# A change to a kernel

A Trainium2 kernel in Tile for eight cores. Each change is traced through the code before it is run; then its result is given, and at the end why.

## The inputs

From the reference program:

~~~python
D_MODEL = 1024
BATCH = 1
SEQ = 1024
DEPTH = 1
CHUNK = 64
QBLK = 128
N_MEM = 256
HEAD_DIM = 64
FOX_HEADS = 8
FOX_W = FOX_HEADS * HEAD_DIM
SWA_HEADS = 8
SWA_KV_HEADS = 2
SWA_Q_W = SWA_HEADS * HEAD_DIM
SWA_KV_W = SWA_KV_HEADS * HEAD_DIM
WINDOW = 128
WINDOW_CHUNKS = WINDOW // CHUNK
MEM_HEADS = 4
MEM_HEAD_DIM = 128
MEM_W = MEM_HEADS * MEM_HEAD_DIM
N_BRANCH = 3
ROPE_THETA = 10000.0
D_FF = ((8 * D_MODEL + 3 * 256 - 1) // (3 * 256)) * 256
EPS = 1e-6
IN_SPLITS = (FOX_W, FOX_W, FOX_W, FOX_HEADS, SWA_Q_W, SWA_KV_W, SWA_KV_W, MEM_W, N_BRANCH * D_MODEL)
D_IN = sum(IN_SPLITS)
kernel_name = 'hybrid_fox_swa_memxattn_gated_block'
_drawn_inputs = setup_float32
def setup_float32(seed: int = 0) -> dict:
    key = jax.random.key(0)
    ks = jax.random.split(key, 20)
    f32 = jnp.float32
    def nrm(k, shape, fan_in):
        return jax.random.normal(k, shape, f32) * (fan_in ** -0.5)
    def gain(k, dim):
        return 1.0 + 0.05 * jax.random.normal(k, (DEPTH, dim), f32)
    return {
        'x': jax.random.normal(ks[0], (BATCH, SEQ, D_MODEL), f32),
        'mem': jax.random.normal(ks[1], (BATCH, N_MEM, D_MODEL), f32),
        'g_mix_pre': gain(ks[2], D_MODEL),
        'g_mix_post': gain(ks[3], D_MODEL),
        'w_in': nrm(ks[4], (DEPTH, D_MODEL, D_IN), D_MODEL),
        'b_fgate': 3.0 + 0.5 * jax.random.normal(ks[5], (DEPTH, FOX_HEADS), f32),
        'b_branch': 0.02 * jax.random.normal(ks[6], (DEPTH, N_BRANCH * D_MODEL), f32),
        'sinks': 0.5 * jax.random.normal(ks[7], (DEPTH, SWA_HEADS), f32),
        'g_mem': gain(ks[8], D_MODEL),
        'w_mem_kv': nrm(ks[9], (DEPTH, D_MODEL, 2 * MEM_W), D_MODEL),
        'w_o_fox': nrm(ks[10], (DEPTH, FOX_W, D_MODEL), FOX_W),
        'w_o_swa': nrm(ks[11], (DEPTH, SWA_Q_W, D_MODEL), SWA_Q_W),
        'w_o_mem': nrm(ks[12], (DEPTH, MEM_W, D_MODEL), MEM_W),
        'w_out': nrm(ks[13], (DEPTH, D_MODEL, D_MODEL), D_MODEL),
        'g_ffn_pre': gain(ks[14], D_MODEL),
        'g_ffn_post': gain(ks[15], D_MODEL),
        'w_ffn_in': nrm(ks[16], (DEPTH, D_MODEL, 2 * D_FF), D_MODEL),
        'w_ffn_out': nrm(ks[17], (DEPTH, D_FF, D_MODEL), D_FF),
    }
def setup_float32(seed=0):
    import zlib
    import numpy as np
    out = dict(_drawn_inputs(seed))
    spreads = {}
    factors = {'b_branch': 8.0, 'sinks': 64.0, 'g_mem': 2.951}
    for name, (base, spread) in spreads.items():
        noise = np.random.default_rng([zlib.crc32(name.encode()), seed]).standard_normal(out[name].shape)
        drawn = base * np.exp(spread * noise) if base else spread * noise
        out[name] = __import__('jax').numpy.asarray(drawn.astype(out[name].dtype))
    for name, factor in factors.items():
        out[name] = (out[name] * factor).astype(out[name].dtype)
    return out
def setup_inputs():
    return {k: jnp.asarray(v).astype(jnp.bfloat16) for k, v in setup_float32(0).items()}
~~~

## The kernel

This version passes the check below. Lines that stand in the diff are not repeated here, as marked.

~~~python
import numpy as np
import ml_dtypes
import concourse.bass as bass
from concourse import mybir
from concourse.kernels.custom_comms.operand import get_peer_info
from concourse.libnrt import PhysicalAddress, logical_to_physical_core_id
bf = mybir.dt.bfloat16
f32 = mybir.dt.float32
A = mybir.ActivationFunctionType
OP = mybir.AluOpType
X = mybir.AxisListType.X
DATA = mybir.DependencyInfo(mybir.DependencyClass.Sync, mybir.DependencyReason.DATA)
G8 = [list(range(8))]
D, S, M, FF = 1024, 1024, 256, 2816
NEG = -1e30
O_FQ, O_FK, O_FV, O_FL, O_SQ, O_SK, O_SV, O_MQ, O_GL = 0, 512, 1024, 1536, 1544, 2056, 2184, 2312, 2824
def input_shard_spec():
    return {"x": (None, ("core_a", "core_b", "hbm"), None)}
def _consts():
    b = np.zeros((128, 512), np.float32)
    b[:, 0:128] = np.eye(128)
    q = np.arange(128)
    b[:, 128:256] = np.where(q[None, :] <= q[:, None], 0.0, NEG)
    b[:, 256:384] = np.where(q[:, None] <= q[None, :], 0.0, NEG)
    for o in (0, 64):
        for i in range(32):
            b[o + 32 + i, 384 + o + i] = -1.0
            b[o + i, 384 + o + 32 + i] = 1.0
    inv = np.float32(10000.0) ** (-np.arange(32, dtype=np.float32) / np.float32(32))
    ang = np.arange(S, dtype=np.float32)[None, :] * inv[:, None].astype(np.float32)
    cs = np.concatenate([np.tile(np.cos(ang), (4, 1)), np.tile(np.sin(ang), (4, 1))], axis=1)
    t = np.zeros((128, 256), np.float32)
    t[:, 0:128] = (q[:, None] <= q[None, :]).astype(np.float32)
    t[:, 128:256] = 1.0
    return b.astype(ml_dtypes.bfloat16), cs.astype(ml_dtypes.bfloat16), t
def kernel(tc, ins, outs):
    nc = tc.nc
    PE, V, ACT, POOL, SP = nc.tensor, nc.vector, nc.scalar, nc.gpsimd, nc.sync
    out = outs[0][0]
    w_in = ins["w_in"][0].rearrange("(k p) c -> p k c", p=128)
    w_mkv = ins["w_mem_kv"][0].rearrange("(k p) c -> p k c", p=128)
    w_out_d = ins["w_out"][0].rearrange("(k p) c -> p k c", p=128)
    w_fi_d = ins["w_ffn_in"][0].rearrange("(k p) c -> p k c", p=128)
    w_fo_d = ins["w_ffn_out"][0].rearrange("(j p) c -> p j c", p=128)
    x_d, mem_d = ins["x"][0], ins["mem"][0]
    cb_np, cs_np, tri_np = _consts()
    cb_d, cs_d, tri_d = nc.inline_tensor(cb_np, "cb"), nc.inline_tensor(cs_np, "cs"), nc.inline_tensor(tri_np, "tri")
    pid = nc.partition_id()
    P = tc.sbuf_pool(name="persist", bufs=1)
    pp = P.__enter__()
    PS = tc.psum_pool(name="psum", bufs=1)
    ps = PS.__enter__()
# ... lines 53 to 65 stand in the diff
    wp = W.__enter__()
    def wt(name, shape, dt=bf):
        return wp.tile(list(shape), dt, name=name, tag=name)
    recv_a = wt("recv_a", [128, 8, 128])
    recv_m = wt("recv_m", [128, 8, 128])
# ... lines 71 to 85 stand in the diff
        return ep.tile(list(shape), dt, name=name, tag=name)
    mb_ = [et(f"memx{b}", [128, D]) for b in range(2)]
    xs_ = [et(f"xs{b}", [128, D]) for b in range(3)]
    junk = [et(f"junk{b}", [128, D]) for b in range(2)]
    wB, wA, cs = et("wB", [128, 8, 128]), et("wA", [128, 8, 128]), et("cs", [128, 2048])
    rA, rB = et("rA", [128, S]), et("rB", [128, S])
    wV, tri = et("wV", [128, 8, 130]), et("tri", [128, 256], f32)
    fq, fk, vf = et("fq", [128, S]), et("fk", [128, S]), et("vf", [128, 8, 65])
    pfs = [et(f"pf{i}", [128, S]) for i in range(3)]
    pTs = [et(f"pT{i}", [128, 8, 128]) for i in range(3)]
    oof, send_f = et("oof", [128, 8, 64]), et("send_f", [64, 8, 128])
    sq, sk, skx = et("sq", [128, S]), et("sk", [128, S]), et("skx", [128, S])
    vs, vsx = et("vs", [128, 8, 65]), et("vsx", [128, 8, 65])
    pw, pwT, oos = et("pw", [128, 8, 128]), et("pwT", [128, 8, 128]), et("oos", [128, 8, 128])
    send_s = et("send_s", [128, 8, 128])
    wMK, wMV, wMQ = et("wMK", [128, 8, 128]), et("wMV", [128, 8, 128]), et("wMQ", [128, 8, 128])
    memT, kmT, vm = et("memT", [128, 8, M]), et("kmT", [128, M]), et("vm", [128, 2, 129])
    mqT, pmq, pm = et("mqT", [128, 512]), et("pmq", [128, 4, M]), et("pm", [128, 2, 4, 128])
    om, send_m = et("om", [128, 4, 128]), et("send_m", [128, 8, 128])
    hs = et("hs", [128, 4, 2, 128])
    hT = [et(f"hT{c}", [128, 8, 2, 128]) for c in range(4)]
    wG, bg, bg32 = et("wG", [128, 8, 384]), et("bg", [128, 3]), et("bg32", [128, 3], f32)
    gz = [et(f"gz{i}", [128, S]) for i in range(3)]
    CC = tc.collective(replica_groups=G8, shared_outs=[t[:] for t in hT] + [recv_a[:], recv_m[:], recv_g[:]], sems=10)
    cc = CC.__enter__()
    *s_h, s_fox, s_swa, s_mem, s_g0, s_g1, s_g2 = cc.sems
    s_gate = (s_g0, s_g1, s_g2)
    kvh, mh, qhalf = pid // 4, pid // 2, pid % 2
    def load_g(i, n):
        SP.dma_start(out=gvec[:, i, :], in_=ins[n][0].rearrange("(k p) -> p k", p=128))
        V.tensor_copy(gv32[:, i, :], gvec[:, i, :])
    SP.dma_start(out=x_own[:], in_=x_d)
    ACT.dma_start(out=cb[:], in_=cb_d[:, :])
    load_g(0, "g_mix_pre")
    for o, c in ((0, O_FQ), (64, O_FK)):
        SP.dma_start(out=wB[:, :, o:o + 64], in_=w_in[:, :, bass.ds(pid * 64 + c, 64)])
    SP.dma_start(out=wA[:, :, 0:64], in_=w_in[:, :, bass.ds(pid * 64 + O_SQ, 64)])
    SP.dma_start(out=wA[:, :, 64:128], in_=w_in[:, :, bass.ds(kvh * 64 + O_SK, 64)])
    POOL.memset(fq[64:67, :], 1.0)
    for t in (vf, vs, vsx):
# ... lines 126 to 135 stand in the diff
    V.tensor_tensor(ms[:], ms2_[:, 0:1], ms2_[:, 1:2], op=OP.add)
    rstd(ms[:], r[:], 1, "x")
    for c in range(2):
        V.tensor_scalar(xs_[0][:, 512 * c:512 * c + 512], x_own[:, 512 * c:512 * c + 512], r[:], None, op0=OP.mult)
    i_h = []
    for c in range(4):
        if c % 2 == 0:
            tp = bank("po"[c // 2], "tp", (128, 4, 128), bf)
        for kk in range(2):
            k = 2 * c + kk
            PE.transpose(tp[:, k % 4, :], xs_[0][:, k * 128:(k + 1) * 128], ident)
        for kk in range(2):
            k = 2 * c + kk
            if k % 2 == 0:
                V.tensor_scalar(hs[:, c, kk, :], tp[:, k % 4, :], gv32[:, 0, k:k + 1], None, op0=OP.mult)
            else:
                ACT.activation(hs[:, c, kk, :], tp[:, k % 4, :], A.Copy, scale=gv32[:, 0, k:k + 1])
        i_h.append(cc.remote_dma_broadcast_einops(hT[c][:], hs[:, c], remote_sem=s_h[c], repeat="R p k f -> S p R k f"))
    for c in range(4):
        cc.wait_inc(s_h[c], i_h[c], acquire=[hT[c][:]])
    def hcols(k, h):
        return hT[k // 2][:, 4 * h:4 * h + 4, k % 2, :]
    first = SP.dma_start(out=wV[:, :, 0:64], in_=w_in[:, :, bass.ds(pid * 64 + O_FV, 64)])
    tc.add_manual_dep(first.ins, cc.last_trigger.ins.name, DATA, reason="sends first")
    with tc.issue_after(first.ins):
        SP.dma_start(out=wV[:, :, 64:128], in_=w_in[:, :, bass.ds(kvh * 64 + O_SV, 64)])
        SP.dma_start(out=wV[:, :, 128:129], in_=w_in[:, :, bass.ds(pid + O_FL, 1)])
        SP.dma_start(out=small[:, 0:1], in_=ins["b_fgate"][0, bass.ds(pid, 1)].partition_broadcast(128))
        SP.dma_start(out=small[:, 1:2], in_=ins["sinks"][0, bass.ds(pid, 1)].partition_broadcast(128))
        for b in range(2):
            SP.dma_start(out=mb_[b][:], in_=mem_d[b * 128:(b + 1) * 128, :])
        load_g(1, "g_mem")
        SP.dma_start(out=cs[:], in_=cs_d[:, :])
        SP.dma_start(out=tri[:], in_=tri_d[:, :])
        SP.dma_start(out=wMK[:], in_=w_mkv[:, :, bass.ds(mh * 128, 128)])
        SP.dma_start(out=wMV[:], in_=w_mkv[:, :, bass.ds(mh * 128 + 512, 128)])
        SP.dma_start(out=wG[:], in_=w_in[:, :, bass.ds(pid * 384 + O_GL, 384)])
        SP.dma_start(out=bg[:], in_=ins["b_branch"][0, bass.ds(pid * 384, 384)].rearrange("(i p) -> p i", p=128))
        SP.dma_start(out=wMQ[:], in_=w_in[:, :, bass.ds(mh * 128 + O_MQ, 128)])
        w_fs, w_m, w_o = wt("w_fs", [128, 8, D]), wt("w_m", [128, 4, D]), wt("w_o", [128, 8, D])
        for h in range(2):
            sl = slice(h * 512, h * 512 + 512)
            SP.dma_start(out=w_fs[0:64, :, sl], in_=ins["w_o_fox"][0].rearrange("(r p) c -> p r c", p=64)[:, :, sl])
# ... lines 179 to 210 stand in the diff
            w, h = (wB, wB, wA, wA)[j], j % 2
            for k in range(2 * c, 2 * c + 2):
                PE.matmul(pqk[j][:], w[:, k, :], hcols(k, h), start=k == 0, stop=k == 7)
    for h in range(2):
        sl = slice(h * 512, h * 512 + 512)
        ACT.activation(fq[0:64, sl], pqk[h][0:64, :], A.Copy, scale=0.125)
        V.tensor_copy(fk[0:64, sl], pqk[h][64:128, :])
    fl = et("fl", [128, 8], f32)
    for g in ((0, 1, 2), (3, 4, 5), (6, 7)):
        n, t0 = len(g), g[0]
        pv = bank("psb"[t0 // 3], "pv", (128, 3, 129))
        for i, t in enumerate(g):
            for k in range(8):
                PE.matmul(pv[:, i, :], hT[k // 2][:, t, k % 2, :], wV[:, k, 0:129], start=k == 0, stop=k == 7)
        V.tensor_scalar(fl[:, t0:t0 + n], pv[:, 0:n, 128], sm32[:, 0:1], None, op0=OP.add)
        V.tensor_copy(vf[:, t0:t0 + n, 0:64], pv[:, 0:n, 0:64])
        ACT.copy(vs[:, t0:t0 + n, 0:64], pv[:, 0:n, 64:128])
    na, ee, ll, lf = (et(n, [128, 8], f32) for n in ("na", "ee", "ll", "lf"))
    V.scalar_tensor_tensor(na[:], fl[:], -1.0, fl[:], op0=OP.mult, op1=OP.min)
    ACT.activation(ee[:], na[:], A.Exp)
    ACT.activation(ll[:], ee[:], A.Ln, bias=1.0)
    V.scalar_tensor_tensor(lf[:], fl[:], 0.0, ll[:], op0=OP.min, op1=OP.subtract)
    pc = bank("p", "pc", (128, 8))
    PE.matmul(pc[:], tri[:, 0:128], lf[:], start=True, stop=False)
    for j in range(1, 8):
        PE.matmul(pc[:, j:8], tri[:, 128:256], lf[:, 0:8 - j], start=False, stop=j == 7)
    ncum, r1, r2 = (et(n, [128, 8], f32) for n in ("ncum", "r1", "r2"))
    ext = et("ext", [128, 8, 3])
    V.tensor_scalar(ncum[:], pc[:], -1.0, None, op0=OP.mult)
    V.tensor_copy(ext[:, :, 0], ncum[:])
    V.tensor_tensor(r1[:], ncum[:], ext[:, :, 0], op=OP.subtract)
    V.tensor_copy(ext[:, :, 1], r1[:])
    V.tensor_tensor(r2[:], r1[:], ext[:, :, 1], op=OP.subtract)
    V.tensor_copy(ext[:, :, 2], r2[:])
    px = bank("p", "px", (128, 8, 128), bf)
# ... lines 246 to 251 stand in the diff
        V.tensor_tensor(rB[:, sl], pqk[2 + h][:], cs[:, 1024 + h * 512:1536 + h * 512], op=OP.mult)
        for o, dst in ((0, sq), (64, sk)):
            pr = bank("bm"[o // 64], "pr")
            PE.matmul(pr[0:64, :], ident[:, o:o + 64], rA[:, sl], start=True, stop=False)
            PE.matmul(pr[0:64, :], perm[:, o:o + 64], rB[:, sl], start=False, stop=True)
            if o == 0:
                ACT.activation(dst[0:64, sl], pr[0:64, :], A.Copy, scale=0.125)
            else:
                ACT.copy(dst[0:64, sl], pr[0:64, :])
    sk4 = sk[0:64, :].rearrange("p (n c) -> p n c", c=128)
    skx4 = skx[0:64, :].rearrange("p (n c) -> p n c", c=128)
    POOL.tensor_copy(skx4[:, :, 0:64], sk4[:, :, 0:64])
    POOL.tensor_copy(skx4[:, 1:8, 64:128], sk4[:, 0:7, 64:128])
    POOL.tensor_copy(skx4[:, 0:1, 64:128], sk4[:, 0:1, 0:64])
    POOL.tensor_copy(vsx[0:64, :, 0:64], vs[0:64, :, 0:64])
    POOL.tensor_copy(vsx[64:128, 1:8, 0:64], vs[64:128, 0:7, 0:64])
    pk = bank("m", "pk", (128, M))
    for k in range(8):
        PE.matmul(pk[:], wMK[:, k, :], memT[:, k, :], start=k == 0, stop=k == 7)
    V.tensor_copy(kmT[:], pk[:])
    pvm = bank("m", "pvm", (128, 2, 128))
    for b in range(2):
        for k in range(8):
            PE.matmul(pvm[:, b, :], memT[:, k, b * 128:(b + 1) * 128], wMV[:, k, :], start=k == 0, stop=k == 7)
    V.tensor_copy(vm[:, :, 0:128], pvm[:])
    pq = bank("m", "pq")
# ... lines 278 to 283 stand in the diff
    es = et("es", [128, 8], f32)
    for h in range(2):
        ss = bank("b", "ss", (128, 4, 128))
        hs_ = slice(4 * h, 4 * h + 4)
        for i in range(4):
            n = 4 * h + i
            PE.matmul(ss[0:64, i, :], sq[0:64, n * 128:n * 128 + 64], skx[0:64, n * 128:(n + 1) * 128], start=True, stop=True)
            PE.matmul(ss[64:128, i, :], sq[0:64, n * 128 + 64:(n + 1) * 128], sk[0:64, n * 128:(n + 1) * 128], start=True, stop=True)
        V.tensor_reduce(nms0[:, hs_], ss[:], axis=X, op=OP.max, negate=True)
        V.tensor_scalar(nms[:, hs_], nms0[:, hs_], nsink[:], None, op0=OP.min)
        for i in range(4):
            n = 4 * h + i
            ACT.activation(pw[:, n, :], ss[:, i, :], A.Exp, bias=nms[:, n:n + 1])
        ACT.activation(es[:, hs_], nms[:, hs_], A.Exp, bias=sm32[:, 1:2])
        ptw = bank("b", "ptw", (128, 4, 128), bf)
        for i in range(4):
            PE.transpose(ptw[:, i, :], pw[:, 4 * h + i, :], ident)
        V.tensor_copy(pwT[:, hs_, :], ptw[:])
        po = bank("b", "pos", (128, 4, 65))
        for i in range(4):
            n = 4 * h + i
            if n == 0:
                PE.matmul(po[0:64, i, :], pwT[0:64, 0, 0:64], vsx[0:64, 0, :], start=True, stop=True)
            else:
                PE.matmul(po[0:64, i, :], pwT[:, n, 0:64], vsx[:, n, :], start=True, stop=True)
            PE.matmul(po[64:128, i, :], pwT[:, n, 64:128], vs[:, n, :], start=True, stop=True)
        dn, rd = et(f"dns{h}", [128, 4, 1], f32), et(f"rds{h}", [128, 4, 1], f32)
        V.tensor_tensor(dn[:], po[:, :, 64:65], es[:, hs_].unsqueeze(2), op=OP.add)
        V.reciprocal(rd[:], dn[:])
        V.tensor_tensor(oos[:, hs_, 64:128], po[:, :, 0:64], rd[:].to_broadcast([128, 4, 64]), op=OP.mult)
        pt2 = bank("b", "pt2s", (128, 4, 128), bf)
        for b in range(4):
            PE.transpose(pt2[64:128, b, :], oos[:, 4 * h + b, 64:128], ident)
        V.tensor_copy(send_s[64:128, hs_, :], pt2[64:128, :, :])
    i_swa = cc.remote_dma_broadcast_einops(recv_a[64:128], send_s[64:128], remote_sem=s_swa, rearrange="R p S f -> S p R f")
    nmm = et("nmm", [128, 4], f32)
    for g in range(2):
        sm = bank("m", "sm", (128, 2, M))
        for i in range(2):
            b = 2 * g + i
            PE.matmul(sm[:, i, :], mqT[:, b * 128:(b + 1) * 128], kmT[:], start=True, stop=True)
# ... lines 325 to 331 stand in the diff
                PE.transpose(ptm[:, j, i, :], pmq[:, 2 * g + i, j * 128:(j + 1) * 128], ident)
        V.tensor_copy(pm[:, :, 2 * g:2 * g + 2, :], ptm[:])
        po = bank("m", "pom", (128, 2, 129))
        for i in range(2):
            for j in range(2):
                PE.matmul(po[:, i, :], pm[:, j, 2 * g + i, :], vm[:, j, :], start=j == 0, stop=j == 1)
        rd = et(f"rdm{g}", [128, 2, 1], f32)
        V.reciprocal(rd[:], po[:, :, 128:129])
        V.tensor_tensor(om[:, 2 * g:2 * g + 2, :], po[:, :, 0:128], rd[:].to_broadcast([128, 2, 128]), op=OP.mult)
    pt_ = bank("m", "pt_", (128, 4, 128), bf)
    for b in range(4):
        PE.transpose(pt_[:, b, :], om[:, b, :], ident)
    V.tensor_copy(send_m[:, bass.ds(qhalf * 4, 4), :], pt_[:])
    i_mem = cc.remote_dma_broadcast_einops(recv_m[:], send_m[:], remote_sem=s_mem, rearrange="R p S f -> S p R f")
    i_gate = []
    with tc.high_priority(offset=-1200):
        for i in range(3):
            for h in range(2):
                sl = slice(h * 512, h * 512 + 512)
# ... lines 351 to 357 stand in the diff
    for h in (1, 0):
        for b in (3, 2, 1, 0):
            i = 4 * h + b
            w = (i + 1) * 128
            pf, pT = pfs[nb % 3], pTs[nb % 3]
            nb += 1
            scs = []
            for c in range(0, w, 512):
                c1 = min(w, c + 512)
                last = c1 == w
                sc = bank("s", "sc")
                PE.matmul(sc[:, 0:c1 - c], fq[0:67, i * 128:(i + 1) * 128], fk[0:67, c:c1], start=True, stop=not last)
                if last:
                    PE.matmul(sc[:, i * 128 - c:w - c], ident, maskq, start=False, stop=True)
                V.tensor_reduce(nmf[:, i:i + 1] if last else nmf0[:, i:i + 1], sc[:, 0:c1 - c], axis=X, op=OP.max, negate=True)
                scs.append((sc, c, c1))
# ... lines 374 to 380 stand in the diff
            if i % 2:
                V.tensor_copy(pT[:, 0:i + 1, :], pp_[:, 0:i + 1, :])
            else:
                ACT.copy(pT[:, 0:i + 1, :], pp_[:, 0:i + 1, :])
            po = bank("o", "pof", (128, 65))
            for j in range(i + 1):
                PE.matmul(po[:], pT[:, j, :], vf[:, j, :], start=j == 0, stop=j == i)
            rd = et(f"rdf{i}", [128, 1], f32)
            V.reciprocal(rd[:], po[:, 64:65])
            V.tensor_scalar(oof[:, i, :], po[:, 0:64], rd[:], None, op0=OP.mult)
        pt2 = bank("o", "pt2", (128, 4, 128), bf)
        for b in range(4):
            PE.transpose(pt2[0:64, b, :], oof[:, 4 * h + b, :], ident)
        V.tensor_copy(send_f[:, 4 * h:4 * h + 4, :], pt2[0:64, :, :])
    i_fox = cc.remote_dma_broadcast_einops(recv_a[0:64], send_f[:], remote_sem=s_fox, rearrange="R p S f -> S p R f")
    EP.__exit__(None, None, None)
    FP = tc.sbuf_pool(name="late", bufs=1, reuse_waits="tile")
    fp = FP.__enter__()
    def lt(name, shape, dt=bf):
        return fp.tile(list(shape), dt, name=name, tag=name)
    recent = []
    def paced(out, in_):
        d = SP.dma_start(out=out, in_=in_)
        if len(recent) >= 3:
            tc.add_manual_dep(d.ins, recent[-3].ins.name, DATA, reason="pacing")
        recent.append(d)
    wfi = []
    for g in range(11):
        t = lt(f"wfi{g}", [128, 8, 2, 256])
        for kh in range(2):
            for ac in range(2):
# ... lines 412 to 477 stand in the diff
    rp = RP.__enter__()
    def rt(name, shape, dt=bf):
# ... lines 480 to 541 stand in the diff
    PS.__exit__(None, None, None)
    P.__exit__(None, None, None)
~~~

## The check

Each version is built for the chip and then run in the instruction-level simulator with its race detector on. The run must end, and the outputs must be finite and agree with the reference within bounds. A version can fail by a data race, a semaphore race, a deadlock, NaN or inf, wrong values, a read of memory that it has not written, or a refusal by the build. The simulator fills memory that was never written with NaN and refuses most reads of bytes that still belong to an earlier tile. Tile gives a tile its slot at its first write; tiles of one tag take their slots in the order in which the code first writes them, while other ready work may be reordered; a deadlock over slots is found when the kernel is built.

## Change 1, to the kernel above

~~~diff
--- before.py
+++ after.py
@@ -53,13 +53,6 @@
     BUFS = {"s": 3, "p": 1, "o": 1, "b": 1, "m": 1, "g": 1}
     def bank(tag, name, shape=(128, 512), dt=f32):
         return ps.tile(list(shape), dt, name=name, tag=tag, bufs=BUFS[tag])
-    class after:
-        def __init__(self, ins):
-            self.c = tc.issue_after(getattr(ins, "ins", ins))
-        def __enter__(self):
-            return self.c.__enter__()
-        def __exit__(self, *a):
-            return self.c.__exit__(*a)
     def pt(name, shape, dt=bf):
         return pp.tile(list(shape), dt, name=name, tag=name)
     W = tc.sbuf_pool(name="wo", bufs=1, side="right")
@@ -71,15 +64,15 @@
     recv_g = wt("recv_g", [128, 8, 3, 128])
     cb = pt("cb", [128, 512])
     ident, maskq, perm = cb[:, 0:128], cb[:, 128:256], cb[:, 384:512]
-    eps, lnhalf = pt("eps", [128, 1], f32), pt("lnhalf", [128, 1], f32)
+    eps, ones = pt("eps", [128, 1], f32), pt("ones", [128, 128])
     V.memset(eps[:], 1e-6)
-    V.memset(lnhalf[:], float(np.log(0.5)))
+    V.memset(ones[:], 1.0 / 1024)
     ACT.preload_act_table_set("natural_log_exp_and_others")
-    gvec = pt("gvec", [128, 3, 8])
-    gv32 = pt("gv32", [128, 3, 8], f32)
+    gvec = pt("gvec", [128, 5, 8])
+    gv32 = pt("gv32", [128, 5, 8], f32)
     small, sm32 = pt("small", [128, 2]), pt("sm32", [128, 2], f32)
     x_own = pt("x_own", [128, D])
-    gp = pt("gp", [128, 2, D])
+    xT = pt("xT", [128, 8, 128])
     EP = tc.sbuf_pool(name="early", bufs=1)
     ep = EP.__enter__()
     def et(name, shape, dt=bf):
@@ -126,10 +119,10 @@
         POOL.memset(t[:, :, 64:65], 1.0)
     POOL.memset(vm[:, :, 128:129], 1.0)
     POOL.memset(send_m[:], 0.0)
-    def rstd(src, dst, n, name, bias=0.0):
+    def rstd(src, dst, n, name):
         l = pp.tile([128, n], f32, name="lr" + name, tag="lr", bufs=4)
         ACT.activation(l[:], src, A.Ln, bias=eps[:])
-        return ACT.activation(dst, l[:], A.Exp, scale=-0.5, bias=bias)
+        return ACT.activation(dst, l[:], A.Exp, scale=-0.5)
     ms2_, ms, r = et("msx2", [128, 2], f32), et("msx", [128, 1], f32), et("rx", [128, 1], f32)
     ACT.activation(junk[0][:, 0:512], x_own[:, 0:512], A.Square, scale=1.0 / 32, accum_out=ms2_[:, 0:1])
     V.tensor_tensor_reduce(junk[1][:, 512:1024], x_own[:, 512:1024], x_own[:, 512:1024], 1.0 / 1024, 0.0, OP.mult, OP.add, ms2_[:, 1:2])
@@ -179,32 +172,12 @@
             SP.dma_start(out=w_fs[64:128, :, sl], in_=ins["w_o_swa"][0].rearrange("(r p) c -> p r c", p=64)[:, :, sl])
             SP.dma_start(out=w_m[:, :, sl], in_=ins["w_o_mem"][0].rearrange("(r p) c -> p r c", p=128)[:, :, sl])
         load_g(2, "g_ffn_pre")
-        SP.dma_start(out=gp[:, 0, :], in_=ins["g_mix_post"][0].partition_broadcast(128))
-        SP.dma_start(out=gp[:, 1, :], in_=ins["g_ffn_post"][0].partition_broadcast(128))
+        load_g(3, "g_mix_post")
+        load_g(4, "g_ffn_post")
         for k in range(0, 8, 2):
             SP.dma_start(out=w_o[:, k:k + 2, :], in_=w_out_d[:, k:k + 2, :])
     V.tensor_copy(sm32[:], small[:])
-    V.tensor_copy(bg32[:], bg[:])
-    msm, rm_ = et("msm", [128, 2], f32), et("rmm", [128, 2], f32)
-    for b in range(2):
-        if b == 0:
-            ACT.activation(junk[1][:], mb_[b][:], A.Square, scale=1.0 / 32, accum_out=msm[:, b:b + 1])
-        else:
-            V.tensor_tensor_reduce(junk[0][:], mb_[b][:], mb_[b][:], 1.0 / 1024, 0.0, OP.mult, OP.add, msm[:, b:b + 1])
-    rstd(msm[:], rm_[:], 2, "m")
-    for b in range(2):
-        V.tensor_scalar(xs_[1 + b][:], mb_[b][:], rm_[:, b:b + 1], None, op0=OP.mult)
-    for g in range(2):
-        tp = bank("bm"[g], "tpm", (128, 4, M), bf)
-        for b in range(2):
-            for k in range(4):
-                PE.transpose(tp[:, k, b * 128:(b + 1) * 128], xs_[1 + b][:, (4 * g + k) * 128:(4 * g + k + 1) * 128], ident)
-        for kk in range(4):
-            k = 4 * g + kk
-            if k % 2 == 0:
-                V.tensor_scalar(memT[:, k, :], tp[:, kk, :], gv32[:, 1, k:k + 1], None, op0=OP.mult)
-            else:
-                ACT.activation(memT[:, k, :], tp[:, kk, :], A.Copy, scale=gv32[:, 1, k:k + 1])
+    V.tensor_scalar(bg32[:], bg[:], -1.0, None, op0=OP.mult)
     pqk = [bank(t, "pqk") for t in "ssgo"]
     for c in range(4):
         for j in range(4):
@@ -246,6 +219,26 @@
     for t in range(8):
         PE.transpose(px[0:3, t, :], ext[:, t, :], ident)
     V.tensor_copy(fk[64:67, :], px[0:3, :, :].rearrange("p t c -> p (t c)"))
+    msm, rm_ = et("msm", [128, 2], f32), et("rmm", [128, 2], f32)
+    for b in range(2):
+        if b == 0:
+            ACT.activation(junk[1][:], mb_[b][:], A.Square, scale=1.0 / 32, accum_out=msm[:, b:b + 1])
+        else:
+            V.tensor_tensor_reduce(junk[0][:], mb_[b][:], mb_[b][:], 1.0 / 1024, 0.0, OP.mult, OP.add, msm[:, b:b + 1])
+    rstd(msm[:], rm_[:], 2, "m")
+    for b in range(2):
+        V.tensor_scalar(xs_[1 + b][:], mb_[b][:], rm_[:, b:b + 1], None, op0=OP.mult)
+    for g in range(2):
+        tp = bank("bm"[g], "tpm", (128, 4, M), bf)
+        for b in range(2):
+            for k in range(4):
+                PE.transpose(tp[:, k, b * 128:(b + 1) * 128], xs_[1 + b][:, (4 * g + k) * 128:(4 * g + k + 1) * 128], ident)
+        for kk in range(4):
+            k = 4 * g + kk
+            if k % 2 == 0:
+                V.tensor_scalar(memT[:, k, :], tp[:, kk, :], gv32[:, 1, k:k + 1], None, op0=OP.mult)
+            else:
+                ACT.activation(memT[:, k, :], tp[:, kk, :], A.Copy, scale=gv32[:, 1, k:k + 1])
     for h in range(2):
         sl = slice(h * 512, h * 512 + 512)
         V.tensor_tensor(rA[:, sl], pqk[2 + h][:], cs[:, sl], op=OP.mult)
@@ -278,6 +271,10 @@
     for k in range(8):
         PE.matmul(pq[:], wMQ[:, k, :], hT[k // 2][:, bass.ds(qhalf * 4, 4), k % 2, :], start=k == 0, stop=k == 7)
     ACT.activation(mqT[:], pq[:], A.Copy, scale=128.0 ** -0.5)
+    tp = bank("g", "tpx", (128, 8, 128), bf)
+    for k in range(8):
+        PE.transpose(tp[:, k, :], x_own[:, k * 128:(k + 1) * 128], ident)
+    ACT.copy(xT[:], tp[:])
     nms0, nms = et("nms0", [128, 8], f32), et("nms", [128, 8], f32)
     nsink = et("nsink", [128, 1], f32)
     V.tensor_scalar(nsink[:], sm32[:, 1:2], -1.0, None, op0=OP.mult)
@@ -325,7 +322,7 @@
         V.tensor_reduce(nmm[:, 2 * g:2 * g + 2], sm[:], axis=X, op=OP.max, negate=True)
         for i in range(2):
             b = 2 * g + i
-            last_exp = ACT.activation(pmq[:, b, :], sm[:, i, :], A.Exp, bias=nmm[:, b:b + 1])
+            ACT.activation(pmq[:, b, :], sm[:, i, :], A.Exp, bias=nmm[:, b:b + 1])
         ptm = bank("m", "ptm", (128, 2, 2, 128), bf)
         for i in range(2):
             for j in range(2):
@@ -351,7 +348,10 @@
                 pg = bank("g", "pg")
                 for k in range(8):
                     PE.matmul(pg[:], wG[:, k, i * 128:(i + 1) * 128], hcols(k, h), start=k == 0, stop=k == 7)
-                V.tensor_scalar(gz[i][:, sl], pg[:], bg32[:, i:i + 1], 0.5, op0=OP.add, op1=OP.mult)
+                ge = ep.tile([128, 512], f32, name="ge", tag="ge", bufs=2)
+                ACT.activation(ge[:], pg[:], A.Exp, bias=bg32[:, i:i + 1], scale=-1.0)
+                POOL.tensor_scalar(ge[:], ge[:], 1.0, None, op0=OP.add)
+                V.reciprocal(gz[i][:, sl], ge[:])
             i_gate.append(cc.remote_dma_broadcast_einops(recv_g[:, :, i, :], gz[i][:], remote_sem=s_gate[i], rearrange="R p (S f) -> S p R f"))
     nmf, nmf0 = et("nmf", [128, 8], f32), et("nmf0", [128, 8], f32)
     nb = 0
@@ -374,7 +374,7 @@
             if h == 1:
                 V.tensor_tensor(nmf[:, i:i + 1], nmf[:, i:i + 1], nmf0[:, i:i + 1], op=OP.min)
             for sc, c, c1 in scs:
-                fox_exp = ACT.activation(pf[:, c:c1], sc[:, 0:c1 - c], A.Exp, bias=nmf[:, i:i + 1])
+                ACT.activation(pf[:, c:c1], sc[:, 0:c1 - c], A.Exp, bias=nmf[:, i:i + 1])
             pp_ = bank("p", "ptp", (128, 8, 128), bf)
             for j in range(i + 1):
                 PE.transpose(pp_[:, j, :], pf[:, j * 128:(j + 1) * 128], ident)
@@ -412,66 +412,84 @@
                 paced(t[:, 4 * kh:4 * kh + 4, ac, :], w_fi_d[:, 4 * kh:4 * kh + 4, ac * FF + g * 256:ac * FF + g * 256 + 256])
         wfi.append(t)
     wfo = []
-    for g in range(11):
-        t = lt(f"wfo{g}", [128, 2, D])
+    def load_wfo(pool, g):
+        t = pool.tile([128, 2, D], bf, name=f"wfo{g}", tag=f"wfo{g}")
         for j in range(2):
             paced(t[:, j, :], w_fo_d[:, 2 * g + j, :])
         wfo.append(t)
+    tmp_tiles = dict(tm=8, lr=2, rr=2)
+    def tm(name, shape=(128, 8, 64), dt=bf):
+        tag = {64: "rr" if dt == bf else "lr", 8: "tm"}[shape[1]]
+        return fp.tile(list(shape), dt, name=name, tag=tag, bufs=tmp_tiles[tag])
+    x1b_ = [lt(f"x1b{h}", [128, 8, 64]) for h in range(2)]
+    x1 = [lt(f"x1f{h}", [128, 8, 64], f32) for h in range(2)]
+    h2T = [lt(f"h2T{h}", [128, 8, 64]) for h in range(2)]
+    for g in range(8):
+        load_wfo(fp, g)
     cc.wait_inc(s_mem, i_mem, acquire=[recv_m[:]])
     cc.wait_inc(s_fox, i_fox, acquire=[recv_a[0:64]])
     cc.wait_inc(s_swa, i_swa, acquire=[recv_a[64:128]])
     for i in range(3):
         cc.wait_inc(s_gate[i], i_gate[i], acquire=[recv_g[:, :, i, :]])
+    HC = [slice(0, 64), slice(64, 128)]
     rm = wt("rm", [128, 4, 1, 128])
     V.tensor_copy(rm[:], recv_m[:].rearrange("p (h two) f -> p h two f", two=2)[:, :, bass.ds(pid // 4, 1), :])
-    with after(fox_exp):
-        ld = ACT.preload_act_table_set("exp_and_others")
-    T = recv_g[:].rearrange("p r i f -> p (r i) f")
-    with after(ld):
-        for i in range(3):
-            last_tanh = ACT.activation(recv_g[:, :, i, :], recv_g[:, :, i, :], A.Tanh)
-    with after(last_tanh):
-        ld = ACT.preload_act_table_set("natural_log_exp_and_others")
-    mT = wt("mT", [128, 8, 128])
-    for g in range(2):
-        ys = [bank(("sss", "bmg")[g][i], f"y{i}", (128, 4, 128)) for i in range(3)]
-        for d in range(4):
-            c = slice((4 * g + d) * 128, (4 * g + d + 1) * 128)
-            for r in range(8):
-                PE.matmul(ys[0][:, d, :], w_fs[0:64, r, c], recv_a[0:64, r, :], start=r == 0, stop=r == 7)
-                PE.matmul(ys[1][:, d, :], w_fs[64:128, r, c], recv_a[64:128, r, :], start=r == 0, stop=r == 7)
-        for d in range(4):
-            c = slice((4 * g + d) * 128, (4 * g + d + 1) * 128)
-            for h in range(4):
-                PE.matmul(ys[2][:, d, :], w_m[:, h, c], rm[:, h, 0, :], start=h == 0, stop=h == 3)
-        ts = []
-        for i in range(3):
-            t = wp.tile([128, 4, 128], bf, name="mt", tag="mt", bufs=4)
-            V.scalar_tensor_tensor(t[:], T[:, 8 * i + 4 * g:8 * i + 4 * g + 4, :], 1.0, ys[i][:], op0=OP.add, op1=OP.mult)
-            ts.append(t)
-        t = wp.tile([128, 4, 128], bf, name="mt", tag="mt", bufs=4)
-        V.tensor_tensor(t[:], ts[0][:], ts[1][:], op=OP.add)
-        V.tensor_tensor(mT[:, 4 * g:4 * g + 4, :], t[:], ts[2][:], op=OP.add)
-    def post_norm(accs, base, gi, tmp, dst, name):
-        ms = pt("pms" + name, [128, 2], f32)
-        for n in range(2):
-            junk = pp.tile([128, 512], bf, name="pj", tag="pj", bufs=2)
-            ACT.activation(junk[:], accs[n][:], A.Square, scale=0.5 / 32, accum_out=ms[:, n:n + 1])
-        m1, r = pt("pm1" + name, [128, 1], f32), pt("pr" + name, [128, 1], f32)
-        V.tensor_tensor(m1[:], ms[:, 0:1], ms[:, 1:2], op=OP.add)
-        rstd(m1[:], r[:], 1, name, lnhalf[:])
-        for n in range(2):
-            sl = slice(n * 512, n * 512 + 512)
-            t = tmp[:, sl]
-            V.scalar_tensor_tensor(t, accs[n][:], r[:], gp[:, gi, sl], op0=OP.mult, op1=OP.mult)
-            V.tensor_tensor(dst[:, sl], t, base[:, sl], op=OP.add)
-    mix = [bank(t, "mix") for t in "po"]
-    for n in range(2):
-        for k in range(8):
-            PE.matmul(mix[n][:], mT[:, k, :], w_o[:, k, n * 512:(n + 1) * 512], start=k == 0, stop=k == 7)
-    x1 = pt("x1", [128, D], f32)
-    with after(ld):
-        post_norm(mix, x_own, 0, x1, x1, "a")
+    eg = recv_g[:].rearrange("p r i f -> p (r i) f")
+    mT = [wt(f"mT{h}", [128, 8, 64]) for h in range(2)]
+    for h in range(2):
+        ys = [bank(("sss", "bmg")[h][i], f"y{i}", (128, 8, 64)) for i in range(3)]
+        for d in range(8):
+            c = slice(d * 128, (d + 1) * 128)
+            for i in range(4):
+                PE.matmul(ys[2][:, d, :], w_m[:, i, c], rm[:, i, 0, HC[h]], start=i == 0, stop=i == 3)
+        for g in range(2):
+            for d in range(4 * g, 4 * g + 4):
+                c = slice(d * 128, (d + 1) * 128)
+                for r in range(8):
+                    PE.matmul(ys[0][:, d, :], w_fs[0:64, r, c], recv_a[0:64, r, HC[h]], start=r == 0, stop=r == 7)
+                    PE.matmul(ys[1][:, d, :], w_fs[64:128, r, c], recv_a[64:128, r, HC[h]], start=r == 0, stop=r == 7)
+            ds_ = slice(4 * g, 4 * g + 4)
+            ts = []
+            for i in (2, 0, 1):
+                t = wp.tile([128, 4, 64], bf, name="mt", tag="mt", bufs=8)
+                V.tensor_tensor(t[:], ys[i][:, ds_, :], eg[:, 8 * i + 4 * g:8 * i + 4 * g + 4, HC[h]], op=OP.mult)
+                ts.append(t)
+            t = wp.tile([128, 4, 64], bf, name="mt", tag="mt", bufs=8)
+            V.tensor_tensor(t[:], ts[0][:], ts[1][:], op=OP.add)
+            V.tensor_tensor(mT[h][:, ds_, :], t[:], ts[2][:], op=OP.add)
+    def bc(ap, n):
+        return ap.unsqueeze(2).to_broadcast([128, n, 64]) if ap.shape[-1] == n else ap.unsqueeze(1).to_broadcast([128, n, 64])
+    def stats(sq, tag, name):
+        st = bank(tag, "st", (128, 64))
+        for d in range(8):
+            PE.matmul(st[:], ones[:], sq[:, d, :], start=d == 0, stop=d == 7)
+        l, r = tm("l" + name, (128, 64), f32), tm("r" + name, (128, 64))
+        ACT.activation(l[:], st[:], A.Ln, bias=eps[:])
+        ACT.activation(r[:], l[:], A.Exp, scale=-0.5)
+        return r
+    def scaled(acc, gi, tag, name):
+        sq, u, t = (tm(n + name) for n in ("sq", "u", "t"))
+        for g in range(2):
+            ds_ = slice(4 * g, 4 * g + 4)
+            ACT.activation(sq[:, ds_, :], acc[:, ds_, :], A.Square)
+            V.tensor_tensor(u[:, ds_, :], acc[:, ds_, :], bc(gv32[:, gi, ds_], 4), op=OP.mult)
+        r = stats(sq, tag, name)
+        V.tensor_tensor(t[:], u[:], bc(r[:], 8), op=OP.mult)
+        return t
+    for h in range(2):
+        mix = bank("po"[h], "mix", (128, 8, 64))
+        for d in range(8):
+            for k in range(8):
+                PE.matmul(mix[:, d, :], w_o[:, k, d * 128:(d + 1) * 128], mT[h][:, k, :], start=k == 0, stop=k == 7)
+        t = scaled(mix, 3, "sb"[h], f"a{h}")
+        x1b, x1f = x1b_[h], x1[h]
+        V.tensor_tensor(x1b[:], t[:], xT[:, :, HC[h]], op=OP.add)
+        POOL.tensor_tensor(x1f[:], t[:], xT[:, :, HC[h]], op=OP.add)
+        sq, u, h2 = tm(f"sqb{h}"), tm(f"ub{h}"), h2T[h]
+        ACT.activation(sq[:], x1b[:], A.Square)
+        V.tensor_tensor(u[:], x1b[:], bc(gv32[:, 2, :], 8), op=OP.mult)
+        r = stats(sq, "sb"[h], f"b{h}")
+        V.tensor_tensor(h2[:], u[:], bc(r[:], 8), op=OP.mult)
     W.__exit__(None, None, None)
     CC.__exit__(None, None, None)
     RP = tc.sbuf_pool(name="rest", bufs=1, side="right", reuse_waits="tile")
@@ -480,62 +498,65 @@
         return rp.tile(list(shape), dt, name=name, tag=name)
     fin = rt("fin", [128, 8, 1024])
     POOL.memset(fin[:], 0.0)
-    CC = tc.collective(replica_groups=G8, shared_outs=[fin[:]], sems=2)
+    CC = tc.collective(replica_groups=G8, shared_outs=[fin[:]], sems=4)
     cc = CC.__enter__()
     s_fin = cc.sems
-    ms2, rr2 = rt("ms2", [128, 1], f32), rt("rr2", [128, 1], f32)
-    h2 = rt("h2", [128, D])
-    ACT.activation(h2[:], x1[:], A.Square, scale=1.0 / 32, accum_out=ms2[:])
-    last = rstd(ms2[:], rr2[:], 1, "b")
-    h2b = rt("h2b", [128, D])
-    V.tensor_scalar(h2b[:], x1[:], rr2[:], None, op0=OP.mult)
-    with after(last):
-        ld = ACT.preload_act_table_set("exp_and_others")
-    h2T = rt("h2T", [128, 8, 128])
-    ph = bank("s", "ph", (128, 8, 128), bf)
-    for k in range(8):
-        PE.transpose(ph[:, k, :], h2b[:, k * 128:(k + 1) * 128], ident)
-    for k in range(8):
-        V.tensor_scalar(h2T[:, k, :], ph[:, k, :], gv32[:, 2, k:k + 1], None, op0=OP.mult)
-    uT = rt("uT", [128, 22, 128])
-    for g in range(11):
-        pu = bank("s", "pu", (128, 2, 2, 128))
-        for ac in range(2):
-            for j in range(2):
-                for k in range(8):
-                    PE.matmul(pu[:, ac, j, :], wfi[g][:, k, ac, j * 128:(j + 1) * 128], h2T[:, k, :], start=k == 0, stop=k == 7)
-        th = rp.tile([128, 2, 128], bf, name="th", tag="th", bufs=3)
-        with after(ld):
-            last = ACT.activation(th[:], pu[:, 0, :, :], A.Tanh, scale=0.5)
-        sl_ = rp.tile([128, 2, 128], f32, name="sl", tag="sl", bufs=3)
-        V.scalar_tensor_tensor(sl_[:], th[:], 1.0, pu[:, 0, :, :], op0=OP.add, op1=OP.mult)
-        V.tensor_tensor(uT[:, 2 * g:2 * g + 2, :], sl_[:], pu[:, 1, :, :], op=OP.mult)
-    with after(last):
-        ld = ACT.preload_act_table_set("natural_log_exp_and_others")
-    yo = [bank(t, "yo") for t in "po"]
-    for j in range(22):
-        for n in range(2):
-            PE.matmul(yo[n][:], uT[:, j, :], wfo[j // 2][:, j % 2, n * 512:(n + 1) * 512], start=j == 0, stop=j == 21)
-    ob = rt("ob", [128, D])
-    yt = rt("yt", [128, D], f32)
-    with after(ld):
-        post_norm(yo, x1, 1, yt, ob, "c")
+    for g in range(8, 11):
+        load_wfo(rp, g)
+    uT = [rt(f"uT{h}", [128, 22, 64]) for h in range(2)]
+    for h in range(2):
+        for j0 in range(0, 22, 4):
+            n = min(4, 22 - j0)
+            pu = bank("s", "pu", (128, 2, 4, 64))
+            for jj in range(n):
+                j = j0 + jj
+                for ac in range(2):
+                    for k in range(8):
+                        PE.matmul(pu[:, ac, jj, :], wfi[j // 2][:, k, ac, (j % 2) * 128:(j % 2 + 1) * 128], h2T[h][:, k, :], start=k == 0, stop=k == 7)
+            e = rp.tile([128, 4, 64], f32, name="e", tag="e", bufs=3)
+            ACT.activation(e[:, 0:n, :], pu[:, 0, 0:n, :], A.Exp, scale=-1.0)
+            p = rp.tile([128, 4, 64], f32, name="p", tag="p", bufs=3)
+            ACT.activation(e[:, 0:n, :], e[:, 0:n, :], A.Identity, bias=1.0)
+            V.reciprocal(e[:, 0:n, :], e[:, 0:n, :])
+            V.tensor_tensor(p[:, 0:n, :], pu[:, 0, 0:n, :], e[:, 0:n, :], op=OP.mult)
+            V.tensor_tensor(uT[h][:, j0:j0 + n, :], p[:, 0:n, :], pu[:, 1, 0:n, :], op=OP.mult)
     def core(rank, arm):
         return PhysicalAddress.from_phys(logical_to_physical_core_id(arm.logical - arm.logical % 8 + rank, arm.node_id_4), node_id=arm.node_id_4)
-    for arm in tc.SwitchCoreId([mybir.EngineType.Pool]):
-        rank = arm.logical % 8
-        peer = get_peer_info(arm.pa, core(0, arm))
-        for n in range(2):
-            sl = slice(n * 512, n * 512 + 512)
-            cc.remote_dma(fin[:, rank, sl], ob[:, sl], remote_sem=s_fin[n], pid=peer.peer_pid, routing_id=peer.peer_routing_id, dma_engine_mask=peer.peer_dma_mask)
-        if rank == 0:
-            got = sum(bin(get_peer_info(core(r, arm), arm.pa).peer_dma_mask).count("1") for r in range(8))
-            for n in range(2):
-                cc.wait_inc(s_fin[n], got, acquire=[fin[:, :, n * 512:n * 512 + 512]])
-    for n in range(2):
-        sl = slice(n * 512, n * 512 + 512)
-        for q in range(2):
-            SP.dma_start(out=out[:, sl].rearrange("(r p) f -> p r f", p=128)[:, 4 * q:4 * q + 4], in_=fin[:, 4 * q:4 * q + 4, sl])
+    yos = []
+    for h in range(2):
+        yo = bank("po"[h], "yo", (128, 8, 64))
+        for d in range(8):
+            for j in range(22):
+                PE.matmul(yo[:, d, :], wfo[j // 2][:, j % 2, d * 128:(d + 1) * 128], uT[h][:, j, :], start=j == 0, stop=j == 21)
+        yos.append(yo)
+    ob = rt("ob", [128, D])
+    for h in range(2):
+        t = scaled(yos[h], 4, "sb"[h], f"c{h}")
+        x2 = rt(f"x2{h}", [128, 8, 64])
+        po = bank("mg"[h], "pob", (128, 8, 128), bf)
+        for g in range(2):
+            ds_ = slice(4 * g, 4 * g + 4)
+            V.tensor_tensor(x2[:, ds_, :], t[:, ds_, :], x1[h][:, ds_, :], op=OP.add)
+            for d in range(4 * g, 4 * g + 4):
+                PE.transpose(po[HC[h], d, :], x2[:, d, :], ident)
+            o, i_ = ob[HC[h], 512 * g:512 * g + 512], po[HC[h], ds_, :].rearrange("p d c -> p (d c)")
+            if g == 0:
+                ACT.copy(o, i_)
+            else:
+                V.tensor_copy(o, i_)
+        for arm in tc.SwitchCoreId([mybir.EngineType.Pool]):
+            rank = arm.logical % 8
+            peer = get_peer_info(arm.pa, core(0, arm))
+            for g in range(2):
+                sl = slice(g * 512, g * 512 + 512)
+                cc.remote_dma(fin[HC[h], rank, sl], ob[HC[h], sl], remote_sem=s_fin[2 * h + g], pid=peer.peer_pid, routing_id=peer.peer_routing_id, dma_engine_mask=peer.peer_dma_mask)
+            if rank == 0:
+                got = sum(bin(get_peer_info(core(r, arm), arm.pa).peer_dma_mask).count("1") for r in range(8))
+                for g in range(2):
+                    cc.wait_inc(s_fin[2 * h + g], got, acquire=[fin[HC[h], :, g * 512:g * 512 + 512]])
+        for g in range(2):
+            sl = slice(g * 512, g * 512 + 512)
+            SP.dma_start(out=out[:, sl].rearrange("(r p) f -> p r f", p=128)[HC[h]], in_=fin[HC[h], :, sl])
     CC.__exit__(None, None, None)
     RP.__exit__(None, None, None)
     FP.__exit__(None, None, None)
~~~

### Trace

1. Hunks in order.
   - The `after` class goes.
   - `lnhalf` and `gp` go; `ones` (1/1024), `xT` and five-row `gvec`/`gv32` arrive.
   - `rstd` loses its bias.
   - `load_g(3)` and `load_g(4)` replace the broadcasts, and `bg32` becomes `-bg`.
   - The mem-norm block moves below the `px` copy (banks b, m).
   - `tpx` (bank g) fills `xT`.
   - Gates become 1/(1+exp) through `ge`.
   - `last_exp` and `fox_exp` go.
   - The tail is rewritten with d_model on partitions, in two 64-token halves: tags `tm`, `lr`, `rr`; banks s, b, m, g, p, o; four `s_fin` semaphores; two `SwitchCoreId` blocks.

2. Does anything still use a removed name? `after`, `lnhalf`, `gp`, `post_norm`, `last_exp` and `fox_exp` had users only in removed lines. The omitted parts of the listing are the ones the diff prints, so the whole kernel is visible. `load_g(3..4)` writes rows 3 and 4 of `[128, 5, 8]`, in range. The `sq` reassigned in the tail shadows the early tile only after its last use.

3. Gate arithmetic. `ACT.activation(ge, pg, A.Exp, bias=bg32, scale=-1.0)` gives exp(-z-b), because `bg32` is now `-bg`. POOL adds 1 in SBUF, so it touches no PSUM, and V writes the reciprocal into `gz`. b is about 0.16 in spread and z about unit, so exp stays finite. Formerly (1+tanh) was twice a sigmoid and the post-norm carried `0.5 / 32` with ln 0.5. Both factors are gone together, so the scale agrees. `recv_g` now arrives holding the sigmoid, and `eg` multiplies `ys` directly.

4. Moved mem block. `memT` is first read by `pk`, written in the code after the block. Do its banks collide with held tiles? `pqk` holds two s, g and o; `pv` takes p, the third s, and b; `tpm` takes b after that `pv` is drained, then m. The later `pr` tiles take b and m behind it. No cycle arises. `xs_[1]` and `xs_[2]` are only written and read inside the block, and `mb_` is loaded earlier.

5. `tpx`: (128, 8, 128) bf16 is 2048 bytes, one bank. Tag g order is `pqk[2]`, `tpx`, `pg`... `pqk[2]` is released by the rA/rB products, whose code precedes `tpx`. `xT` lives in `pp`, so it survives the early pool.

6. SBUF.
   - Late: wfi 11×8192 = 90112; eight wfo 32768; x1b 2048, x1 4096, h2T 2048; tm 8192, lr 512, rr 256. Total 140032.
   - Right pool: recv 2048+2048+6144, weights 16384+8192+16384, rm 1024, mT 2048, mt 8×512 = 4096. Total 58368, as before.
   - Persist is about 6000: cb 1024, x_own 2048, xT 2048, ones 256 and small tiles.
   - The sum is near 204400 against about 212992, a margin above 5 KiB. The early phase adds 4096 for `ge` and stays lower. `rest` is 16384+12288+5632+3072+3072+2048+2048 = 44544, below what `wo` frees.

7. Mixing loops. h=0 uses three s slots, h=1 uses b, m, g. Each y is 8×64×4 = 2048 bytes. Can a `start` clear an open group's bits? For ys[0] and ys[1] the r loop alternates two different banks, and within each bank d finishes before d+1 starts. The Trainium skill's PSUM page says `first_mm` clears bits, not data, so finished d columns keep their sums. `mix`, `yo` and `pu` run groups one after another too. V reads columns 0..3 of ys[0] while PE is due to write 4..7 of the same bank; Tile orders same-bank accesses of two engines within a tensor, so that is not a collision. The same covers ACT `Square` beside V's product on `acc`, and `pob` between its two copies.

8. `mt` order: `(2, 0, 1)` puts y2·g2, y0·g0, y1·g1 in `ts`; the sum is symmetric. Four tiles per g with eight slots; each releases after its sum.

9. `stats`: `ones` [128,128] times sq[:, d, :] [128,64], summed over d, gives the mean over 1024 features on every partition. 1/1024 is exact in bf16. `bc`: gv32 slices have last size 4 or 8 equal to n, so they broadcast over tokens; `r` has 64, so it broadcasts over d. `t` is acc·g·r, matching the post-norm, and adding `xT` gives x1 transposed. `h2T` is x1·g_ffn_pre·r. Each V instruction has at most one PSUM input.

10. Temporary slots. `tm` per half: sq, u, t, sqb, ub; ten tiles, then six at the end, in eight slots. The ninth, `sqb1`, needs `sqa0`, read already by stats. `lr` and `rr` have two slots each; in the order a0, b0, a1 the slot of a0 is freed after ACT's Exp for `lr` and after V's multiply for `rr`. Could r of b0 be blocked by its own successor? No: a1 is produced behind b0 in code order. `st` takes s then b; b's earlier y is drained before `mT[1]` is complete, hence before mix of h=1.

11. FFN. j0 = 0, 4, ..., 20, last n = 2. j=21 reads wfi[10], columns 128:256, in range. exp(-a), Identity+1 and reciprocal, then a·sigmoid·b; finite for ordinary a. Only exp, ln, square, copy and identity are used, under the preloaded `natural_log_exp_and_others`; the Trainium skill's ScalarE page calls the cheap ones filler in every set. `wfo` 8 to 10 load into `rp` before `yo` reads them, in list order 0..10.

12. Output. `x2[:, d, :]` [128,64] transposes to `po[HC[h], d, :]` [64,128], bf16 in and out, contiguous 128 elements: the shape already used by `pt2[64:128...]`. `ob[HC[h], 512g:...]` receives d = 4g..4g+3, 512 columns. Right.

13. Remote sends. Each (h, g) has its own semaphore s_fin[2h+g], indices 0..3 of four, so a wait cannot be met by another half's increment. Could rank 0's Pool wait in half 0 hang? Its own half-0 send precedes the wait, other ranks' half-0 sends need nothing from rank 0's half 1, and no Pool compute lies between. `fin[HC[h], :, sl]` is acquired before the SP store; the other half lands on other partitions. The store writes rows p in HC of each r-block, so all rows are covered over both halves. Whether a 64-partition remote DMA increments on every masked engine is not decided by printed lines; `recv_a[64:128]` is a 64-partition transfer of another call.

14. Weighing. No line shows a missing writer, an illegal operand, a slot cycle or a scale error. The riskiest new access is the twice-entered switch with half-partition `remote_dma` into `fin`; the per-half semaphores and `acquire=[fin[HC[h], :, ...]]` close it. The version is expected to pass.

Verdict before the run: it passes the check (chance of passing: 77 in 100).

### Result

The version was refused by the build.

~~~text
ValueError: Not accumulating in float32! This might be a precision bug. Fix or silence `with nc.allow_low_precision(reason=...):`
~~~

## Trying a fix

The message says that some instruction does not accumulate in float32, and names no line or tile. Comparing each new instruction with the passing kernel leaves one new form. `V.reciprocal(gz[i][:, sl], ge[:])` writes its result into `gz`, whose tiles are bf16 by the default of `et`. Every other reciprocal (`rd`, `e`) writes float32. The new matmuls fill `bank` tiles of the default float32, only transposes have bf16 banks, and bf16 outputs of adds and products were there before. So the gate line of the change very likely sets off the refusal, a point step 3 passed over. A repair can take the reciprocal in float32 and round afterwards. Making `gz` float32 would alter the send to the bf16 `recv_g`, so the reciprocal goes in place into `ge`, and a copy rounds it into `gz`.

~~~diff
--- before.py
+++ after.py
@@ -352,5 +352,6 @@
                 ACT.activation(ge[:], pg[:], A.Exp, bias=bg32[:, i:i + 1], scale=-1.0)
                 POOL.tensor_scalar(ge[:], ge[:], 1.0, None, op0=OP.add)
-                V.reciprocal(gz[i][:, sl], ge[:])
+                V.reciprocal(ge[:], ge[:])
+                V.tensor_copy(gz[i][:, sl], ge[:])
             i_gate.append(cc.remote_dma_broadcast_einops(recv_g[:, :, i, :], gz[i][:], remote_sem=s_gate[i], rearrange="R p (S f) -> S p R f"))
     nmf, nmf0 = et("nmf", [128, 8], f32), et("nmf0", [128, 8], f32)
~~~

The reciprocal now has a float32 output, and the copy from float32 to bf16 is a form already used for `ext`. In-place reciprocal is the form used on `e`. No space is added, and both instructions stay on one tile, whose two slots are released after the copy. What remains is whether the refusal hid a second fault: the counts of the 64-partition `remote_dma` calls, the two switches, or the bf16 rounding in the tail. Chance of passing: 72 in 100.

The patched version passed the check.

The run confirms that writing the reciprocal in float32 is enough for the build, and that no second fault was hidden. It says nothing of a chip, where the patched version was not run. The patch keeps the whole change and adds one VectorE copy per `ge` tile. It meets the build's test rather than mending a wrong value: by the Trainium skill's page on VectorE that engine computes in fp32 internally, and `gz` still receives the reciprocal rounded to bf16, so no gain in precision should be read into the pass. "leaves one new form" is too narrow: `A.Identity` and `POOL.tensor_scalar` are new here too, but both write float32.

## Why change 1 failed

The deciding rule is that the builder wants a float32 destination for a VectorE `reciprocal` unless it stands under `with nc.allow_low_precision(reason=...)`, even though that instruction sums nothing. It comes from the refusal together with the passing run, whose only difference is the destination and the copy behind it. A bf16 output alone is not refused: the earlier gate line, a `V.tensor_scalar` with `op0=OP.add, op1=OP.mult`, wrote bf16 into `gz` and built. Until the change, no reciprocal wrote to the gate tiles, which kept these lines clear of the rule.

On a chip. The build refuses this version, so no program exists and nothing reaches a chip.

The trace in hindsight. Step 3 went wrong. It reached the deciding line and said only that "V writes the reciprocal into `gz`", then tested finiteness and the missing factor of one half. The output dtype was never set beside the instruction, although the tile's declaration and the default `dt=bf` are both printed. Step 14's "No line shows ... an illegal operand" rested on that gap.

Step 13's hang question had the wrong basis, since `cc.wait_inc` by default executes nothing and holds no engine; later accesses of the `acquire=` buffers wait.

To carry over. When a change adds a VectorE `reciprocal`, look up the dtype of its destination tile and compare it with the kernel's other reciprocals: in this case a reciprocal written straight to a bf16 tile was refused, and one written to an f32 tile and then copied to bf16 was accepted.
